# A change to a kernel

A Trainium2 kernel in Tile for eight cores. Each change is traced through the code before it is run; then its result is given, and at the end why.

## The inputs

From the reference program:

~~~python
D_MODEL = 1024
BATCH = 1
SEQ = 256
DEPTH = 2
CHUNK = 64
N_MIXERS = 2
N_SSM_LAYERS = (DEPTH + N_MIXERS - 1) // N_MIXERS
N_ATTN_LAYERS = DEPTH // N_MIXERS
SSM_GROUP = 16
SSM_GROUPS = D_MODEL // SSM_GROUP
SSM_STATE = 64
DT_MIN = 1e-3
DT_MAX = 1e-1
DIFF_HEAD_DIM = 64
DIFF_HEADS = D_MODEL // (2 * DIFF_HEAD_DIM)
V_HEAD_DIM = 2 * DIFF_HEAD_DIM
ROPE_THETA = 10000.0
Q_BLOCK = 128
N_EXPERT_GROUPS = 4
EXPERTS_PER_GROUP = 8
TOP_K = 2
D_EXPERT = D_MODEL // 4
EPS = 1e-6
kernel_name = "hybrid_s5_diffattn_hiermoe_stream"
_drawn_inputs = setup_float32
def setup_float32(seed: int = 0) -> dict:
    key = jax.random.key(0)
    ks = jax.random.split(key, 32)
    f32 = jnp.float32
    def nrm(k, shape, scale):
        return jax.random.normal(k, shape, f32) * scale
    NA, NB, L = N_SSM_LAYERS, N_ATTN_LAYERS, DEPTH
    G, P, HG = SSM_GROUPS, SSM_STATE, SSM_GROUP
    NG, NE, F = N_EXPERT_GROUPS, EXPERTS_PER_GROUP, D_EXPERT
    D = D_MODEL
    n_idx = jnp.arange(P, dtype=f32)
    return {
        'x': nrm(ks[0], (BATCH, SEQ, D), 1.0),
        'norm_mix_g': 1.0 + nrm(ks[1], (L, D), 0.02),
        'norm_ffn_g': 1.0 + nrm(ks[2], (L, D), 0.02),
        'final_norm_g': 1.0 + nrm(ks[3], (D,), 0.02),
        'ssm_w_in': nrm(ks[4], (NA, D, D), D ** -0.5),
        'ssm_lam_re': -0.5 + nrm(ks[5], (NA, G, P), 0.01),
        'ssm_lam_im': math.pi * n_idx + nrm(ks[6], (NA, G, P), 0.01),
        'ssm_log_dt': jax.random.uniform(ks[7], (NA, G), f32, math.log(DT_MIN), math.log(DT_MAX)),
        'ssm_b_re': nrm(ks[8], (NA, G, P, HG), (0.5 / HG) ** 0.5),
        'ssm_b_im': nrm(ks[9], (NA, G, P, HG), (0.5 / HG) ** 0.5),
        'ssm_c_re': nrm(ks[10], (NA, G, HG, P), (0.5 / P) ** 0.5),
        'ssm_c_im': nrm(ks[11], (NA, G, HG, P), (0.5 / P) ** 0.5),
        'ssm_d': nrm(ks[12], (NA, D), 1.0),
        'ssm_w_glu': nrm(ks[13], (NA, D, 2 * D), D ** -0.5),
        'attn_w_qkv': nrm(ks[14], (NB, D, 3 * D), D ** -0.5),
        'attn_lambda_q1': nrm(ks[15], (NB, DIFF_HEAD_DIM), 0.1),
        'attn_lambda_k1': nrm(ks[16], (NB, DIFF_HEAD_DIM), 0.1),
        'attn_lambda_q2': nrm(ks[17], (NB, DIFF_HEAD_DIM), 0.1),
        'attn_lambda_k2': nrm(ks[18], (NB, DIFF_HEAD_DIM), 0.1),
        'attn_subln_g': 1.0 + nrm(ks[19], (NB, V_HEAD_DIM), 0.02),
        'attn_w_o': nrm(ks[20], (NB, D, D), D ** -0.5),
        'moe_w_router_group': nrm(ks[21], (L, D, NG), D ** -0.5),
        'moe_b_router_group': nrm(ks[22], (L, NG), 0.01),
        'moe_w_router_expert': nrm(ks[23], (L, D, NG, NE), D ** -0.5),
        'moe_b_router_expert': nrm(ks[24], (L, NG, NE), 0.01),
        'moe_w_gate': nrm(ks[25], (L, NG, NE, D, F), D ** -0.5),
        'moe_w_up': nrm(ks[26], (L, NG, NE, D, F), D ** -0.5),
        'moe_w_down': nrm(ks[27], (L, NG, NE, F, D), F ** -0.5),
    }
def setup_float32(seed=0):
    import zlib
    import numpy as np
    out = dict(_drawn_inputs(seed))
    spreads = {}
    factors = {'final_norm_g': 3.013, 'ssm_lam_re': 8.0, 'attn_subln_g': 3.108}
    for name, (base, spread) in spreads.items():
        noise = np.random.default_rng([zlib.crc32(name.encode()), seed]).standard_normal(out[name].shape)
        drawn = base * np.exp(spread * noise) if base else spread * noise
        out[name] = __import__('jax').numpy.asarray(drawn.astype(out[name].dtype))
    for name, factor in factors.items():
        out[name] = (out[name] * factor).astype(out[name].dtype)
    return out
def setup_inputs():
    return {k: jnp.asarray(v).astype(jnp.bfloat16) for k, v in setup_float32(0).items()}
~~~

## The kernel

This version passes the check below. Parts that the changes do not touch are left out, as marked.

~~~python
import math
import numpy as np
import ml_dtypes
from concourse import mybir
import concourse.bass as bass
F32 = mybir.dt.float32
BF = mybir.dt.bfloat16
AF = mybir.ActivationFunctionType
ALU = mybir.AluOpType
AX = mybir.AxisListType
G8 = [list(range(8))]
C8 = ("core_a", "core_b", "hbm")
EPS = 1e-6
MAGIC = 12582912.0
LAMBDA_INIT = 0.8 - 0.6 * math.exp(-0.3)
def input_shard_spec():
    grp = (None, C8, None)
    return {
        "ssm_w_in": (None, None, C8),
        "ssm_lam_re": grp,
        "ssm_lam_im": grp,
        "ssm_log_dt": (None, C8),
# ... lines 23 to 32 left out
def _constants():
    bf = ml_dtypes.bfloat16
    ident = np.eye(128, dtype=np.float32)
    perm = np.zeros((128, 128), np.float32)
# ... lines 37 to 40 left out
    cos = np.tile(np.cos(ang), (4, 1))
# ... lines 42 to 46 left out
    c1 = np.concatenate([ident, np.tile(steps[None], (128, 1)), perm, mask], 1).astype(bf)
    f2 = np.concatenate([cos, sins], 1) * np.float32(64 ** -0.25)
    return c1, np.ascontiguousarray(f2.astype(np.float32))
def kernel(tc, ins, outs):
# ... lines 51 to 53 left out
    V, A, PE, GP, SP = nc.vector, nc.scalar, nc.tensor, nc.gpsimd, nc.sync
# ... lines 55 to 57 left out
    SYNC = mybir.DependencyInfo(mybir.DependencyClass.Sync, mybir.DependencyReason.DATA)
    H = [slice(0, 128), slice(128, 256)]
    with tc.sbuf_pool(name="sb", bufs=1) as sb, tc.sbuf_pool(name="wk", bufs=2) as wk, \
# ... lines 61 to 63 left out
        def T(name, shape, dt=BF):
            return cur[0].tile(shape, dt, name=name)
        def K4(shape, dt=BF):
            return k4.tile(shape, dt, name="k4", tag="k4")
        def W(n, s, d=F32):
            return wk.tile(s, d, name=n, tag=n)
        psum = [None]
        def P(shape, dt=F32):
            return psum[0].tile(shape, dt, name="ps", tag="b")
        gates = [None]
        def load(dst, src):
            i = SP.dma_start(out=dst, in_=src)
            if gates[0] is not None:
                tc.add_manual_dep(i.ins, gates[0].ins.name, SYNC, reason="load gate")
            return i
        def bc(ap, axis, shape):
            return ap.unsqueeze(axis).to_broadcast(shape)
        epst = T("epst", [128, 1], F32); onef = T("onef", [128, 1], F32); warm1 = T("warm1", [128, 1], F32)
# ... lines 82 to 101 left out
        lamv = T("lamv", [128, 4, 64])
# ... lines 103 to 122 left out
            def later(dst, src):
                smalls.append((dst, src))
            def some(n):
                for dst, src in smalls[:n]:
                    SP.dma_start(out=dst, in_=src)
                del smalls[:n]
# ... lines 129 to 143 left out
        ident, steps = c1t[:, 0:128], c1t[:, 128:169]
        perm, amask = c1t[:, 169:297], c1t[:, 297:425]
        rcos, rsin = f2t[:, 0:256], f2t[:, 256:512]
        wgu = [[None] * 4, [None] * 4]
        wdn = [None, None]
        def load_gu(l, e, parts=(0, 1)):
            slot = (4 * l + e) % 6
            if wgu[l][e] is None:
                wgu[l][e] = sb.tile([128, 2, 8, 256], BF, name=f"wgu{slot}", tag=f"wgu{slot}")
            for s in parts:
                load(wgu[l][e][:, s], ins[("moe_w_gate", "moe_w_up")[s]][l, 0, e].rearrange("(k p) f -> p k f", p=128))
        def load_dn(l, es):
            if wdn[l] is None:
                wdn[l] = sb.tile([128, 4, 2, 1024], BF, name="wdn", tag="wdn")
            for e in es:
                load(wdn[l][:, e], ins["moe_w_down"][l, 0, e].rearrange("(f p) d -> p f d", p=128))
# ... lines 160 to 170 left out
        def warm(n):
            for _ in range(n):
                PE.matmul(wbank[:, 0:256], lhsT=wz[:, 0:128], rhs=wz[:], start=True, stop=True)
        def collective(dsts, n):
            return tc.collective(replica_groups=G8, shared_outs=[d[:] for d in dsts], sems=n)
        def send(cc, i, dst, src, kind="repeat", pat="R p f -> S p R f"):
            inc = cc.remote_dma_broadcast_einops(dst, src, remote_sem=cc.sems[i], **{kind: pat})
            cc.wait_inc(cc.sems[i], inc, acquire=[dst])
        wbank = warmp.tile([128, 512], F32, name="wbank")
# ... lines 180 to 184 left out
        vec = T("vec", [128, 5], F32)
        dskf, gown = vec[:, 0:1], vec[:, 1:4]
        wrg = T("wrg", [128, 2, 36], F32)
        sublf = T("sublf", [128, 1], F32)
        lamp = T("lamp", [128, 2, 64], F32); lams = T("lams", [128, 2], F32); nlam = T("nlam", [128, 1], F32)
        with tc.psum_pool(name="ps1", bufs=3) as p1, tc.psum_pool(name="pss", bufs=1) as pss, \
# ... lines 191 to 193 left out
            BX = T("BX", [128, 2, 8, 4, 2, 16]); CX = T("CX", [128, 2, 8, 4, 2, 16])
            KT = T("KT", [128, 8, 128]); CTm = T("CTm", [128, 2, 4, 2, 16]); r8 = T("r8", [128, 2, 4, 32], F32)
# ... lines 196 to 224 left out
            def powm(t, c, m0):
                return t[:, c, :, m0:m0 + 8].rearrange("p i m -> p m i").unsqueeze(3).to_broadcast(S8)
            S_ps = pss.tile([128, 4, 512], F32, name="S_ps")
# ... lines 228 to 263 left out
            BT = T("BT", [128, 2, 8, 128])
            def bt_transposes(c):
                pt = P([128, 8, 128], BF)
                for m in range(8):
                    PE.transpose(pt[:, m], BX[:, c, m].rearrange("p i q h -> p (i q h)"), ident)
                return pt
# ... lines 270 to 328 left out
            def cx(c, q):
                y2 = (ya, yb)[c]
                s = slice(q * 64, q * 64 + 64)
                V.tensor_tensor(CX[s, c, :, :, q], y2[s, 0], y2[s, 1], ALU.subtract if c == 0 else ALU.add)
# ... lines 333 to 337 left out
            SC = S_ps[:, :, 0:64].rearrange("p i (c n) -> p c i n", c=2)
            S2 = [128, 2, 4, 32]
            rc2 = bc(rcs, 1, S2)
            mA = T("mA", S2, F32); mB = T("mB", S2, F32); v2 = T("v2", S2, F32); z2 = T("z2", S2, F32)
            V.tensor_tensor(mA[:], SC, rc2, ALU.mult)
            V.tensor_tensor(mB[:, 0], SC[:, 1], rs2[:, 0], ALU.mult)
            V.tensor_tensor(mB[:, 1], SC[:, 0], rs2[:, 1], ALU.mult)
            cx(0, 0)
            V.tensor_tensor(v2[:], mA[:], mB[:], ALU.add)
            cx(0, 1)
            V.tensor_tensor_scan(out=z2[:].rearrange("p c i n -> p (c i n)"), data0=r8[:].rearrange("p c i n -> p (c i n)"),
                                 data1=v2[:].rearrange("p c i n -> p (c i n)"), initial=0.0, op0=ALU.mult, op1=ALU.add)
            nA = T("nA", S2, F32); nB = T("nB", S2, F32); Sr = T("Sr", S2)
            cx(1, 0)
# ... lines 352 to 354 left out
            cx(1, 1)
            V.tensor_tensor(Sr[:], nA[:], nB[:], ALU.add)
            pk = P([128, 8, 32])
            for i in range(4):
                for m in range(8):
                    for c in range(2):
                        PE.matmul(pk[32 * i:32 * i + 32, m], lhsT=BX[:, c, m, i].rearrange("p q h -> p (q h)"), rhs=CTm[:, c, i].rearrange("p q h -> p (q h)"),
                                  start=(c == 0), stop=(c == 1), tile_position=(0, 32 * i))
            for i in range(4):
                s = slice(32 * i, 32 * i + 32)
                A.copy(KT[s, :, s], pk[s])
            for l in range(2):
                GP.tensor_scalar(wrg[:, l], wr[:, l], gown[:, 1 + l:2 + l], None, ALU.mult)
            warm(4)
            py = P([128, 32, 8])
            pyf = py[:].rearrange("p n j -> p (n j)")
            PE.matmul(pyf, lhsT=diagD[:], rhs=uhf, start=True, stop=False)
            PE.matmul(pyf, lhsT=diagD[:], rhs=ul[:], start=False, stop=False)
            for m in range(8):
                PE.matmul(py[:, :, m:8], lhsT=KT[:, m], rhs=uh[:, :, 0:8 - m], start=False, stop=False)
            for c in range(2):
                for j in range(8):
                    for i in range(4):
                        PE.matmul(py[32 * i:32 * i + 32, 1:32, j], lhsT=CX[:, c, j, i].rearrange("p q h -> p (q h)"), rhs=Sr[:, c, i, 0:31],
                                  start=False, stop=False, tile_position=(0, 32 * i))
            PE.matmul(pyf[:, 0:256], lhsT=wz[:, 0:128], rhs=wz[:], start=False, stop=True)
            for h in range(2):
                A.activation(out=gT[:, H[h]], in_=pyf[:, H[h]], func=AF.Gelu_apprx_tanh)
            pt = P([128, 256], BF)
            for a in range(2):
                PE.transpose(pt[:, H[a]], xown[:, a], ident)
            warm(10)
            V.tensor_copy(xo[:], pt[:])
            V.tensor_scalar(xog[:], xo[:], gown[:, 1:2], None, ALU.mult)
            V.tensor_scalar(gh0[:], gown[:, 1:2], 0.5, None, ALU.mult)
        with tc.psum_pool(name="ps2", bufs=7) as p2, tc.sbuf_pool(name="s2", bufs=1) as s2:
            psum[0] = p2
            cur[0] = s2
            def partials(xo32, l, h, pl):
                sq = W("sqo", [128, 128])
                A.activation(out=sq[:], in_=xo32[:, H[h]], func=AF.Square)
                if pl is None:
                    pl = P([128, 2, 64])
                PE.matmul(pl[:, h, 0:1], lhsT=sq[:], rhs=onef[:], start=True, stop=True)
                if l is not None:
                    PE.matmul(pl[:, h, 1:37], lhsT=xo32[:, H[h]], rhs=wrg[:, l], start=True, stop=True)
                return pl
            def send_partials(cc, i, p, pl):
                V.tensor_copy(p.lp[:], pl[:, :, 0:p.n])
                send(cc, i, p.lall[:].rearrange("p r a n -> p r (a n)"), p.lp[:].rearrange("p a n -> p (a n)"))
            def rstd(nm, lall, n):
                lsum = T(f"lsum{nm}", [128, 2, n], F32)
                V.tensor_reduce(out=lsum[:].rearrange("p a n -> p (a n)"), in_=lall[:].rearrange("p r a n -> p (a n) r"), axis=AX.X, op=ALU.add)
                rt = T(f"rt{nm}", [128, 2], F32)
                A.activation(out=rt[:], in_=lsum[:, :, 0], func=AF.Sqrt, bias=epst[:])
                V.reciprocal(rt[:], rt[:])
                return lsum, rt
            def bcast_rt(rt):
                pb = P([128, 256])
                for a in range(2):
                    mi = PE.matmul(pb[:, H[a]], lhsT=rt[:, a:a + 1].to_broadcast([128, 128]), rhs=identf[:], start=True, stop=True)
                return pb, mi
            class Pub:
                pass
            def publication(nm, n):
                p = Pub()
                p.nm, p.n = nm, n
                p.hT = K4([128, 8, 256])
                p.lall = sb.tile([128, 8, 2, n], F32, name=f"lall{nm}")
                p.lp = T(f"lp{nm}", [128, 2, n], F32)
                p.xb = T(f"xb{nm}", [128, 2, 128])
                return p
            wqkv = sb.tile([128, 8, 3, 128], BF, name="wqkv")
            w_o = sb.tile([128, 8, 128], BF, name="w_o")
            def gu(l, e, hT, mid=None):
                pg = P([128, 2, 256]); pu_ = P([128, 2, 256])
                first = None
                for hs in (H if e == 0 else [slice(0, 256)]):
                    for s, pp in enumerate((pg, pu_)):
                        for f in range(2):
                            for k in range(8):
                                mi = PE.matmul(pp[:, f, hs], lhsT=wgu[l][e][:, s, k, f * 128:(f + 1) * 128], rhs=hT[:, k, hs], start=(k == 0), stop=(k == 7))
                                first = first or mi
                        if mid is not None and s == 0:
                            mid()
                            mid = None
                return (pg, pu_), first
            def moe_start(l, pub, mid):
                pgu, gates[0] = gu(l, 0, pub.hT, mid)
                return pgu
            pidv = nc.vector.partition_id()
            gall = K4([128, 8, 256])
            pm0 = publication("m0", 37)
            x1 = T("x1", [128, 256], F32)
            with collective([gall, pm0.hT, pm0.lall], 5) as cc:
                for h in range(2):
                    send(cc, 3 + h, gall[:, :, H[h]], gT[:, H[h]])
                pvl = P([128, 256]); pgt = P([128, 256])
                tg = T("tg", [128, 256], F32); tv = T("tv", [128, 256], F32)
                for h in range(2):
                    for k in range(8):
                        PE.matmul(pgt[:, H[h]], lhsT=wglu[:, k, 1], rhs=gall[:, k, H[h]], start=(k == 0), stop=(k == 7))
                    for k in range(8):
                        PE.matmul(pvl[:, H[h]], lhsT=wglu[:, k, 0], rhs=gall[:, k, H[h]], start=(k == 0), stop=(k == 7))
                    A.activation(out=tg[:, H[h]], in_=pgt[:, H[h]], func=AF.Tanh, scale=0.5)
                    V.scalar_tensor_tensor(out=tv[:, H[h]], in0=tg[:, H[h]], scalar=1.0, in1=pvl[:, H[h]], op0=ALU.add, op1=ALU.mult)
                    V.scalar_tensor_tensor(out=pm0.xb[:, h], in0=tv[:, H[h]], scalar=gh0[:], in1=xog[:, H[h]], op0=ALU.mult, op1=ALU.add)
                    V.scalar_tensor_tensor(out=x1[:, H[h]], in0=tv[:, H[h]], scalar=0.5, in1=xo[:, H[h]], op0=ALU.mult, op1=ALU.add)
                    send(cc, h, pm0.hT[:, :, H[h]], pm0.xb[:, h])
                pl = partials(x1, 0, 0, None)
                def finish_m0():
                    partials(x1, 0, 1, pl)
                    send_partials(cc, 2, pm0, pl)
                def loads_m0():
                    load_gu(0, 2)
                    load_gu(0, 3)
                    load_dn(0, range(4))
                    qv = ins["attn_w_qkv"][0].rearrange("(k p) (s c) -> p k s c", p=128, s=3)
                    for s in range(3):
                        load(wqkv[:, :, s], qv[:, :, s, bass.ds(pid * 128, 128)])
                    load(f2t[:], f2d[:, :])
                    load(w_o[:], ins["attn_w_o"][0].rearrange("(k p) c -> p k c", p=128))
                    load_gu(1, 0)
                gu0 = moe_start(0, pm0, finish_m0)
                loads_m0()
            def moe(l, pub, gu0, extra=lambda: None):
                hT = pub.hT
                hid = [None] * 4
                pgu = [gu0, None, None, None]
                lsum, rt = rstd(f"m{l}", pub.lall, 37)
                pgu[1], _ = gu(l, 1, hT)
                pb, _ = bcast_rt(rt)
                lg = W("lg", [128, 2, 36])
                V.tensor_tensor(lg[:], lsum[:, :, 1:37], bc(rt[:], 2, [128, 2, 36]), ALU.mult)
                gm = W("gm", [128, 2]); gl = W("gl", [128, 2, 4]); gb = W("gb", [128, 2, 4]); gbm = W("gbm", [128, 2]); oh = W("oh", [128, 2, 4])
                gs = W("gs", [128, 2]); gw = W("gw", [128, 2])
                V.tensor_tensor(gb[:], lg[:, :, 0:4], bc(brg[:, l], 1, [128, 2, 4]), ALU.add)
                V.tensor_reduce(out=gm[:], in_=lg[:, :, 0:4], axis=AX.X, op=ALU.max, negate=True)
                V.tensor_reduce(out=gbm[:], in_=gb[:], axis=AX.X, op=ALU.max)
                V.tensor_tensor(oh[:], gb[:], bc(gbm[:], 2, [128, 2, 4]), ALU.is_ge)
                for a in range(2):
                    A.activation(out=gl[:, a], in_=lg[:, a, 0:4], func=AF.Exp, bias=gm[:, a:a + 1], accum_out=gs[:, a:a + 1])
                el = W("el", [128, 2, 4, 8]); bs = W("bs", [128, 2, 4, 8]); es = W("es", [128, 2, 8]); bse = W("bse", [128, 2, 8])
                ohb = bc(oh[:], 3, [128, 2, 4, 8])
                V.tensor_tensor(el[:], lg[:, :, 4:36].rearrange("p a (g e) -> p a g e", g=4), ohb, ALU.mult)
                V.tensor_tensor(bs[:, 0], bre[:, l].rearrange("p (g e) -> p g e", g=4), bc(oh[:, 0], 2, [128, 4, 8]), ALU.mult)
                V.tensor_reduce(out=es[:], in_=el[:].rearrange("p a g e -> p a e g"), axis=AX.X, op=ALU.add)
                V.tensor_tensor(bs[:, 1], bre[:, l].rearrange("p (g e) -> p g e", g=4), bc(oh[:, 1], 2, [128, 4, 8]), ALU.mult)
                em = W("em", [128, 2]); ep = W("ep", [128, 2, 8]); esm = W("esm", [128, 2])
                V.tensor_reduce(out=em[:], in_=es[:], axis=AX.X, op=ALU.max, negate=True)
                for a in range(2):
                    A.activation(out=ep[:, a], in_=es[:, a], func=AF.Exp, bias=em[:, a:a + 1], accum_out=esm[:, a:a + 1])
                V.tensor_reduce(out=bse[:], in_=bs[:].rearrange("p a g e -> p a e g"), axis=AX.X, op=ALU.add)
                V.reciprocal(gs[:], gs[:])
                V.tensor_tensor(gl[:], gl[:], oh[:], ALU.mult)
                V.tensor_tensor(gs[:], gs[:], rt[:], ALU.mult)
                V.tensor_reduce(out=gw[:], in_=gl[:], axis=AX.X, op=ALU.add)
                ohg = W("ohg", [128, 2, 4]); tk = W("tk", [128, 2, 8]); m8 = W("m8", [128, 2, 8])
                V.reciprocal(esm[:], esm[:])
                V.tensor_tensor(gw[:], gw[:], gs[:], ALU.mult)
                for a in range(2):
                    V.scalar_tensor_tensor(out=bse[:, a], in0=ep[:, a], scalar=esm[:, a:a + 1], in1=bse[:, a], op0=ALU.mult, op1=ALU.add)
                V.tensor_tensor(ohg[:], oh[:], bc(gw[:], 2, [128, 2, 4]), ALU.mult)
                for a in range(2):
                    V.max(out=m8[:, a], in_=bse[:, a])
                ts = W("ts", [128, 2])
                for a in range(2):
                    V.scalar_tensor_tensor(out=tk[:, a], in0=bse[:, a], scalar=m8[:, a, 1:2], in1=ep[:, a], op0=ALU.is_ge, op1=ALU.mult, accum_out=ts[:, a:a + 1])
                V.reciprocal(ts[:], ts[:])
                cmb = W("cmb", [128, 2, 4, 8])
                for a in range(2):
                    V.scalar_tensor_tensor(out=cmb[:, a], in0=bc(tk[:, a], 1, [128, 4, 8]), scalar=ts[:, a:a + 1], in1=bc(ohg[:, a], 2, [128, 4, 8]), op0=ALU.mult, op1=ALU.mult)
                cown = W("cown", [128, 2, 4], BF)
                V.tensor_copy(cown[:], cmb[:].rearrange("p a g e -> p a (g e)")[:, :, bass.ds(pidv * 4, 4)])
                rb = T(f"rbm{l}", [128, 256], F32)
                A.copy(rb[:], pb[:])
                extra()
                cbs = W("cbs", [128, 4, 256], BF)
                def bcast_comb():
                    for e2 in range(2):
                        pc = P([128, 2, 256])
                        for j in range(2):
                            for a in range(2):
                                PE.matmul(pc[:, j, H[a]], lhsT=cown[:, a, 2 * e2 + j:2 * e2 + j + 1].to_broadcast([128, 128]), rhs=ident, start=True, stop=True)
                        A.copy(cbs[:, 2 * e2:2 * e2 + 2], pc[:])
                gsb = [None] * 4; sgb = [None] * 4; sub = [None] * 4
                def act_gate(e):
                    gsb[e] = W("gs_", [128, 2, 256], BF); sgb[e] = W("sg", [128, 2, 256], BF)
                    V.tensor_tensor(gsb[e][:], pgu[e][0][:], bc(rb[:], 1, [128, 2, 256]), ALU.mult)
                    A.activation(out=sgb[e][:], in_=gsb[e][:], func=AF.Silu)
                def act_up(e):
                    sub[e] = W("su", [128, 2, 256], BF)
                    V.tensor_tensor(sub[e][:], pgu[e][1][:], sgb[e][:], ALU.mult)
                def act_comb(e):
                    hid[e] = T(f"hid{l}_{e}", [128, 2, 256])
                    V.tensor_tensor(hid[e][:], sub[e][:], bc(cbs[:, e], 1, [128, 2, 256]), ALU.mult)
                pgu[2], _ = gu(l, 2, hT)
                act_gate(0)
# ... lines 553 to 559 left out
                act_gate(2)
                act_up(2)
                act_comb(2)
                act_gate(3)
                act_up(3)
                act_comb(3)
                return hid
            def lambda_full():
                V.tensor_scalar(sublf[:], vec[:, 4:5], 1.0 - LAMBDA_INIT, None, ALU.mult)
                V.tensor_tensor(lamp[:, 0], lamv[:, 0], lamv[:, 1], ALU.mult)
                V.tensor_tensor(lamp[:, 1], lamv[:, 2], lamv[:, 3], ALU.mult)
                V.tensor_reduce(out=lams[:], in_=lamp[:], axis=AX.X, op=ALU.add)
                A.activation(out=lams[:], in_=lams[:], func=AF.Exp)
                V.scalar_tensor_tensor(out=nlam[:], in0=lams[:, 1:2], scalar=-LAMBDA_INIT, in1=lams[:, 0:1], op0=ALU.add, op1=ALU.subtract)
            hid = moe(0, pm0, gu0, lambda_full)
            def sum_slots(rv):
                ps = P([128, 128])
                for r in range(8):
                    PE.matmul(ps[:], lhsT=ident, rhs=rv[:, r], start=(r == 0), stop=(r == 7))
                return ps
            def evac(pd):
                part = W("part", [128, 8, 128], BF)
                A.copy(part[:, 0:4], pd[0][:])
                V.tensor_copy(part[:, 4:8], pd[1][:])
                return part
            pa = publication("a", 1)
            x2 = T("x2", [128, 256], F32)
            x1g = T("x1g", [128, 256], F32)
            GP.tensor_scalar(x1g[:], x1[:], gown[:, 0:1], None, ALU.mult)
            rvs = [T(f"rv0_{h}", [128, 8, 128]) for h in range(2)]
            pqk = [None]; pv = [None]
            def qk_half(h):
                if h == 0:
                    pqk[0] = P([128, 2, 256]); pv[0] = P([128, 2, 128])
                for s in range(2):
                    for k in range(8):
                        PE.matmul(pqk[0][:, s, H[h]], lhsT=wqkv[:, k, s], rhs=pa.hT[:, k, H[h]], start=(k == 0), stop=(k == 7))
            def v_half(h):
                for k in range(8):
                    PE.matmul(pv[0][:, h], lhsT=pa.hT[:, k, H[h]], rhs=wqkv[:, k, 2], start=(k == 0), stop=(k == 7))
            def down_t(h, es, pd):
                for e in es:
                    for d in range(8):
                        for f in range(2):
                            PE.matmul(pd[d // 4][:, d % 4], lhsT=wdn[0][:, e, f, d * 128:(d + 1) * 128], rhs=hid[e][:, f, H[h]],
                                      start=(e == 0 and f == 0 and d % 4 == 0), stop=(e == 3 and f == 1 and d % 4 == 3), skip_group_check=True)
            def x2_half(cc, h):
                ps = sum_slots(rvs[h])
                V.scalar_tensor_tensor(out=pa.xb[:, h], in0=ps[:], scalar=gown[:, 0:1], in1=x1g[:, H[h]], op0=ALU.mult, op1=ALU.add)
                V.tensor_tensor(x2[:, H[h]], ps[:], x1[:, H[h]], ALU.add)
                send(cc, 2 + h, pa.hT[:, :, H[h]], pa.xb[:, h])
            with collective(rvs + [pa.hT, pa.lall], 5) as cc:
                pds = [[P([128, 4, 128]) for _ in range(2)] for _ in range(2)]
                down_t(0, range(4), pds[0])
                part = evac(pds[0])
                send(cc, 0, rvs[0][:], part[:], "rearrange", "R p S f -> S p R f")
                down_t(1, range(3), pds[1])
                x2_half(cc, 0)
                down_t(1, [3], pds[1])
                part = evac(pds[1])
                send(cc, 1, rvs[1][:], part[:], "rearrange", "R p S f -> S p R f")
                pl = partials(x2, None, 0, None)
                qk_half(0)
                x2_half(cc, 1)
                pl = partials(x2, None, 1, pl)
                send_partials(cc, 4, pa, pl)
                v_half(0)
                qk_half(1)
                v_half(1)
            _, rt = rstd("a", pa.lall, 1)
            pb, gates[0] = bcast_rt(rt)
            load_gu(1, 1)
            load_gu(1, 2)
            load_gu(1, 3)
            rc = T("rc", [128, 2, 256], F32)
            V.tensor_tensor(rc[:, 0], rcos, pb[:], ALU.mult)
            V.tensor_tensor(rc[:, 1], rsin, pb[:], ALU.mult)
            vs = T("vs", [128, 2, 128])
            qkb = T("qkb", [128, 2, 256])
            A.copy(qkb[:], pqk[0][:])
            for a in range(2):
                A.activation(out=vs[:, a], in_=pv[0][:, a], func=AF.Copy, scale=rt[:, a:a + 1])
            pqp = P([128, 2, 256])
            PE.matmul(pqp[:].rearrange("p a t -> p (a t)"), lhsT=perm, rhs=qkb[:].rearrange("p a t -> p (a t)"), start=True, stop=True)
            r1 = T("r1", [128, 2, 256]); r2 = T("r2", [128, 2, 256]); qk = T("qk", [128, 2, 256])
            V.tensor_tensor(r1[:], pqk[0][:], bc(rc[:, 0], 1, [128, 2, 256]), ALU.mult)
            V.tensor_tensor(r2[:], pqp[:], bc(rc[:, 1], 1, [128, 2, 256]), ALU.mult)
            V.tensor_tensor(qk[:], r1[:], r2[:], ALU.add)
            oT = T("oT", [128, 2, 128])
            mx = T("mx", [128, 2, 2], F32); sm = T("sm", [128, 2, 2], F32); ex = T("ex", [128, 2, 2, 256])
            psc = {}
            for a in range(2):
                nk = (a + 1) * 128
                for c in range(2):
                    cs = slice(c * 64, c * 64 + 64)
                    psc[a, c] = P([128, 256])
                    PE.matmul(psc[a, c][:, 0:nk], lhsT=qk[cs, 0, H[a]], rhs=qk[cs, 1, 0:nk], start=True, stop=False, tile_position=(c * 64, 0))
                    PE.matmul(psc[a, c][:, a * 128:nk], lhsT=ident, rhs=amask, start=False, stop=True)
            for a in range(2):
                nk = (a + 1) * 128
                for c in range(2):
                    V.tensor_reduce(out=mx[:, a, c:c + 1], in_=psc[a, c][:, 0:nk], axis=AX.X, op=ALU.max, negate=True)
                for c in range(2):
                    A.activation(out=ex[:, a, c, 0:nk], in_=psc[a, c][:, 0:nk], func=AF.Exp, scale=1.0, bias=mx[:, a, c:c + 1], accum_out=sm[:, a, c:c + 1])
            A.activation(out=warm1[:], in_=epst[:], func=AF.Sqrt)
            os_ = T("os", [128, 2], F32)
            o32 = T("o32", [128, 2, 128], F32)
            for a in range(2):
                nk = (a + 1) * 128
                V.reciprocal(sm[:, a], sm[:, a])
                V.tensor_tensor(sm[:, a, 1:2], sm[:, a, 1:2], nlam[:], ALU.mult)
                ptt = P([128, 2, 2, 128], BF)
                for c in range(2):
                    for b in range(a + 1):
                        PE.transpose(ptt[:, c, b], ex[:, a, c, H[b]], ident)
                exT = T(f"exT{a}", [128, 2, 2, 128])
                V.tensor_copy(exT[:, :, 0:a + 1], ptt[:, :, 0:a + 1])
                po = P([128, 2, 128])
                for c in range(2):
                    for b in range(a + 1):
                        PE.matmul(po[:, c], lhsT=exT[:, c, b], rhs=vs[:, b], start=(b == 0), stop=(b == a))
                oc = T(f"oc{a}", [128, 128], F32)
                A.activation(out=oc[:], in_=po[:, 0], func=AF.Copy, scale=sm[:, a, 0:1])
                V.scalar_tensor_tensor(out=o32[:, a], in0=po[:, 1], scalar=sm[:, a, 1:2], in1=oc[:], op0=ALU.mult, op1=ALU.add)
                A.activation(out=oc[:], in_=o32[:, a], func=AF.Square, scale=128 ** -0.5, accum_out=os_[:, a:a + 1])
            A.activation(out=os_[:], in_=os_[:], func=AF.Sqrt, bias=epst[:])
            V.reciprocal(os_[:], os_[:])
            on = T("on", [128, 2, 128])
            oall = K4([128, 8, 256])
            pm1 = publication("m1", 37)
            x3 = T("x3", [128, 256], F32)
            x2g = T("x2g", [128, 256], F32)
            GP.tensor_scalar(x2g[:], x2[:], gown[:, 2:3], None, ALU.mult)
            with collective([oall, pm1.hT, pm1.lall], 5) as cc:
                poT = P([128, 2, 128], BF)
                for a in range(2):
                    V.tensor_scalar(on[:, a], o32[:, a], os_[:, a:a + 1], None, ALU.mult)
                    PE.transpose(poT[:, a], on[:, a], ident)
                    V.tensor_scalar(oT[:, a], poT[:, a], sublf[:, 0:1], None, ALU.mult)
                    send(cc, a, oall[:, :, H[a]], oT[:, a])
                pm = P([128, 256])
                for h in range(2):
                    for k in range(8):
                        PE.matmul(pm[:, H[h]], lhsT=w_o[:, k], rhs=oall[:, k, H[h]], start=(k == 0), stop=(k == 7))
                    V.scalar_tensor_tensor(out=pm1.xb[:, h], in0=pm[:, H[h]], scalar=gown[:, 2:3], in1=x2g[:, H[h]], op0=ALU.mult, op1=ALU.add)
                    V.tensor_tensor(x3[:, H[h]], pm[:, H[h]], x2[:, H[h]], ALU.add)
                    send(cc, 2 + h, pm1.hT[:, :, H[h]], pm1.xb[:, h])
                pl = partials(x3, 1, 0, None)
                def finish_m1():
                    partials(x3, 1, 1, pl)
                    send_partials(cc, 4, pm1, pl)
                gu0 = moe_start(1, pm1, finish_m1)
                load_dn(1, range(4))
            hid = moe(1, pm1, gu0)
            x3r = T("x3r", [128, 2, 128], F32)
            for a in range(2):
                px = P([128, 128])
                PE.matmul(px[:], lhsT=x3[:, H[a]], rhs=identf[:], start=True, stop=True)
                A.copy(x3r[:, a], px[:])
            rvs = [T(f"rv1_{h}", [128, 8, 128]) for h in range(2)]
            rr = [T(f"rr{h}", [128, 8, 65], F32) for h in range(2)]
# ... lines 721 to 725 left out
            with collective(rvs + rr, 4) as cc:
                def final_half(h):
                    ps = sum_slots(rvs[h])
                    V.tensor_tensor(x4[:, h], ps[:], x3r[:, h], ALU.add)
                    sq = W("sqf", [128, 128])
                    A.activation(out=sq[:], in_=x4[:, h], func=AF.Square, scale=1.0 / 32, accum_out=pay[:, h, 64:65])
                    V.tensor_tensor(pay[:, h, 0:64].bitcast(BF), x4[:, h], gfr[:], ALU.mult)
                    send(cc, 2 + h, rr[h][:], pay[:, h])
                for h in range(2):
                    pd = [P([128, 512]) for _ in range(2)]
                    for e in range(4):
                        if h == 1 and e == 2:
                            final_half(0)
                        for f in range(2):
                            for dh in range(2):
                                PE.matmul(pd[dh][:], lhsT=hid[e][:, f, H[h]], rhs=wdn[1][:, e, f, dh * 512:(dh + 1) * 512], start=(e == 0 and f == 0), stop=(e == 3 and f == 1))
                    part = W("part", [128, 8, 128], BF)
                    A.copy(part[:, 0:4], pd[0][:].rearrange("p (s c) -> p s c", s=4))
                    V.tensor_copy(part[:, 4:8], pd[1][:].rearrange("p (s c) -> p s c", s=4))
                    send(cc, h, rvs[h][:], part[:], "rearrange", "R p S f -> S p R f")
                final_half(1)
                for h in range(2):
                    V.tensor_reduce(out=rf[:, h:h + 1], in_=rr[h][:, :, 64], axis=AX.X, op=ALU.add)
                    A.activation(out=rf[:, h:h + 1], in_=rf[:, h:h + 1], func=AF.Sqrt, bias=epst[:])
                    V.reciprocal(rf[:, h:h + 1], rf[:, h:h + 1])
# ... lines 751 to 755 left out
~~~

## The check

Each version is built for the chip and then run in the instruction-level simulator with its race detector on. The run must end, and the outputs must be finite and agree with the reference within bounds. A version can fail by a data race, a semaphore race, a deadlock, NaN or inf, wrong values, a read of memory that it has not written, or a refusal by the build. The simulator fills memory that was never written with NaN and refuses most reads of bytes that still belong to an earlier tile. Tile gives a tile its slot at its first write; tiles of one tag take their slots in the order in which the code first writes them, while other ready work may be reordered; a deadlock over slots is found when the kernel is built. The race detector takes semaphore waits and drains, with what follows from them, as order. Queue order serves between TensorE's matmuls and transposes, except in the row-tile case below; on another engine it does not order a compute instruction's write after an earlier compute instruction's read, whatever the distance. It also counts as data races, when nothing orders them, two engines on one PSUM bank and 32-partition quadrant, reads included; two matmuls from different row tiles of one tiling mode into one bank and quadrant; and two Pool instructions in which different Q7 cores both read or both write the same 16 partitions, the cores being counted from each operand's start partition. A wait on an engine's compute instruction covers its earlier compute instructions. Most reads of SBUF or PSUM bytes last written under another tensor's name are refused, padding included.

## Change 1, to the kernel above

~~~diff
--- before.py
+++ after.py
@@ -387,6 +387,10 @@
             V.tensor_copy(xo[:], pt[:])
             V.tensor_scalar(xog[:], xo[:], gown[:, 1:2], None, ALU.mult)
             V.tensor_scalar(gh0[:], gown[:, 1:2], 0.5, None, ALU.mult)
+            V.tensor_scalar(sublf[:], vec[:, 4:5], 1.0 - LAMBDA_INIT, None, ALU.mult)
+            V.tensor_tensor(lamp[:, 0], lamv[:, 0], lamv[:, 1], ALU.mult)
+            V.tensor_tensor(lamp[:, 1], lamv[:, 2], lamv[:, 3], ALU.mult)
+            V.tensor_reduce(out=lams[:], in_=lamp[:], axis=AX.X, op=ALU.add)
         with tc.psum_pool(name="ps2", bufs=7) as p2, tc.sbuf_pool(name="s2", bufs=1) as s2:
             psum[0] = p2
             cur[0] = s2
@@ -430,6 +434,7 @@
                 pg = P([128, 2, 256]); pu_ = P([128, 2, 256])
                 first = None
                 for hs in (H if e == 0 else [slice(0, 256)]):
+                    first = None
                     for s, pp in enumerate((pg, pu_)):
                         for f in range(2):
                             for k in range(8):
@@ -477,13 +482,15 @@
                     load_gu(1, 0)
                 gu0 = moe_start(0, pm0, finish_m0)
                 loads_m0()
-            def moe(l, pub, gu0, extra=lambda: None):
+            def moe(l, pub, gu0, extra=lambda: None, extra2=lambda: None):
                 hT = pub.hT
                 hid = [None] * 4
                 pgu = [gu0, None, None, None]
                 lsum, rt = rstd(f"m{l}", pub.lall, 37)
                 pgu[1], _ = gu(l, 1, hT)
                 pb, _ = bcast_rt(rt)
+                rb = T(f"rbm{l}", [128, 256], F32)
+                A.copy(rb[:], pb[:])
                 lg = W("lg", [128, 2, 36])
                 V.tensor_tensor(lg[:], lsum[:, :, 1:37], bc(rt[:], 2, [128, 2, 36]), ALU.mult)
                 gm = W("gm", [128, 2]); gl = W("gl", [128, 2, 4]); gb = W("gb", [128, 2, 4]); gbm = W("gbm", [128, 2]); oh = W("oh", [128, 2, 4])
@@ -504,6 +511,7 @@
                 V.tensor_reduce(out=em[:], in_=es[:], axis=AX.X, op=ALU.max, negate=True)
                 for a in range(2):
                     A.activation(out=ep[:, a], in_=es[:, a], func=AF.Exp, bias=em[:, a:a + 1], accum_out=esm[:, a:a + 1])
+                extra()
                 V.tensor_reduce(out=bse[:], in_=bs[:].rearrange("p a g e -> p a e g"), axis=AX.X, op=ALU.add)
                 V.reciprocal(gs[:], gs[:])
                 V.tensor_tensor(gl[:], gl[:], oh[:], ALU.mult)
@@ -526,9 +534,6 @@
                     V.scalar_tensor_tensor(out=cmb[:, a], in0=bc(tk[:, a], 1, [128, 4, 8]), scalar=ts[:, a:a + 1], in1=bc(ohg[:, a], 2, [128, 4, 8]), op0=ALU.mult, op1=ALU.mult)
                 cown = W("cown", [128, 2, 4], BF)
                 V.tensor_copy(cown[:], cmb[:].rearrange("p a g e -> p a (g e)")[:, :, bass.ds(pidv * 4, 4)])
-                rb = T(f"rbm{l}", [128, 256], F32)
-                A.copy(rb[:], pb[:])
-                extra()
                 cbs = W("cbs", [128, 4, 256], BF)
                 def bcast_comb():
                     for e2 in range(2):
@@ -563,15 +568,13 @@
                 act_gate(3)
                 act_up(3)
                 act_comb(3)
+                extra2()
                 return hid
-            def lambda_full():
-                V.tensor_scalar(sublf[:], vec[:, 4:5], 1.0 - LAMBDA_INIT, None, ALU.mult)
-                V.tensor_tensor(lamp[:, 0], lamv[:, 0], lamv[:, 1], ALU.mult)
-                V.tensor_tensor(lamp[:, 1], lamv[:, 2], lamv[:, 3], ALU.mult)
-                V.tensor_reduce(out=lams[:], in_=lamp[:], axis=AX.X, op=ALU.add)
+            def lambda_exp():
                 A.activation(out=lams[:], in_=lams[:], func=AF.Exp)
+            def lambda_end():
                 V.scalar_tensor_tensor(out=nlam[:], in0=lams[:, 1:2], scalar=-LAMBDA_INIT, in1=lams[:, 0:1], op0=ALU.add, op1=ALU.subtract)
-            hid = moe(0, pm0, gu0, lambda_full)
+            hid = moe(0, pm0, gu0, lambda_exp, lambda_end)
             def sum_slots(rv):
                 ps = P([128, 128])
                 for r in range(8):
@@ -579,8 +582,8 @@
                 return ps
             def evac(pd):
                 part = W("part", [128, 8, 128], BF)
-                A.copy(part[:, 0:4], pd[0][:])
-                V.tensor_copy(part[:, 4:8], pd[1][:])
+                V.tensor_copy(part[:, 0:4], pd[0][:])
+                A.copy(part[:, 4:8], pd[1][:])
                 return part
             pa = publication("a", 1)
             x2 = T("x2", [128, 256], F32)
@@ -594,6 +597,19 @@
                 for s in range(2):
                     for k in range(8):
                         PE.matmul(pqk[0][:, s, H[h]], lhsT=wqkv[:, k, s], rhs=pa.hT[:, k, H[h]], start=(k == 0), stop=(k == 7))
+            qkb = T("qkb", [128, 2, 256])
+            r1 = T("r1", [128, 2, 256], F32); r2 = T("r2", [128, 2, 256], F32); qk = T("qk", [128, 2, 256])
+            pqp = [None]
+            def rope_copy(h):
+                A.copy(qkb[:, :, H[h]], pqk[0][:, :, H[h]])
+                V.tensor_tensor(r1[:, :, H[h]], pqk[0][:, :, H[h]], bc(rcos[:, H[h]], 1, [128, 2, 128]), ALU.mult)
+            def rope_mix(h):
+                if h == 0:
+                    pqp[0] = P([128, 2, 256])
+                for s in range(2):
+                    PE.matmul(pqp[0][:, s, H[h]], lhsT=perm, rhs=qkb[:, s, H[h]], start=True, stop=True)
+                V.tensor_tensor(r2[:, :, H[h]], pqp[0][:, :, H[h]], bc(rsin[:, H[h]], 1, [128, 2, 128]), ALU.mult)
+                V.tensor_tensor(r1[:, :, H[h]], r1[:, :, H[h]], r2[:, :, H[h]], ALU.add)
             def v_half(h):
                 for k in range(8):
                     PE.matmul(pv[0][:, h], lhsT=pa.hT[:, k, H[h]], rhs=wqkv[:, k, 2], start=(k == 0), stop=(k == 7))
@@ -623,67 +639,68 @@
                 x2_half(cc, 1)
                 pl = partials(x2, None, 1, pl)
                 send_partials(cc, 4, pa, pl)
+                rope_copy(0)
                 v_half(0)
+                rope_mix(0)
                 qk_half(1)
+                rope_copy(1)
                 v_half(1)
             _, rt = rstd("a", pa.lall, 1)
             pb, gates[0] = bcast_rt(rt)
             load_gu(1, 1)
             load_gu(1, 2)
             load_gu(1, 3)
-            rc = T("rc", [128, 2, 256], F32)
-            V.tensor_tensor(rc[:, 0], rcos, pb[:], ALU.mult)
-            V.tensor_tensor(rc[:, 1], rsin, pb[:], ALU.mult)
             vs = T("vs", [128, 2, 128])
-            qkb = T("qkb", [128, 2, 256])
-            A.copy(qkb[:], pqk[0][:])
+            mx = T("mx", [128, 2, 2], F32); sm = T("sm", [128, 2, 2], F32); ex = T("ex", [128, 2, 2, 256])
+            rw = T("rw", [128, 2], F32); os_ = T("os", [128, 2], F32); e2 = T("e2", [128, 2], F32)
+            at = T("at", [128, 2, 256]); atT = T("atT", [128, 2, 2, 128]); oT = T("oT", [128, 2, 128])
+            sqa = T("sqa", [128, 128])
+            psc = [None, None]; po = [None, None]
+            def scale_qk(h):
+                V.tensor_tensor(qk[:, :, H[h]], r1[:, :, H[h]], bc(pb[:, H[h]], 1, [128, 2, 128]), ALU.mult)
+            def scores(a):
+                nk = (a + 1) * 128
+                psc[a] = P([128, 2, 256])
+                for c in range(2):
+                    PE.matmul(psc[a][:, c, a * 128:nk], lhsT=ident, rhs=amask, start=(c == 0), stop=False, skip_group_check=True)
+                for c in range(2):
+                    cs = slice(c * 64, c * 64 + 64)
+                    PE.matmul(psc[a][:, c, 0:nk], lhsT=qk[cs, 0, H[a]], rhs=qk[cs, 1, 0:nk], start=False, stop=True, tile_position=(c * 64, 0), skip_group_check=True)
+            def softmax(a):
+                nk = (a + 1) * 128
+                V.tensor_reduce(out=mx[:, a], in_=psc[a][:, :, 0:nk], axis=AX.X, op=ALU.max, negate=True)
+                for c in (1, 0):
+                    A.activation(out=ex[:, a, c, 0:nk], in_=psc[a][:, c, 0:nk], func=AF.Exp, scale=1.0, bias=mx[:, a, c:c + 1], accum_out=sm[:, a, c:c + 1])
+            def mix(a):
+                nk = (a + 1) * 128
+                V.reciprocal(rw[:, a:a + 1], sm[:, a, 1:2])
+                V.scalar_tensor_tensor(out=rw[:, a:a + 1], in0=rw[:, a:a + 1], scalar=nlam[:, 0:1], in1=sm[:, a, 0:1], op0=ALU.mult, op1=ALU.mult)
+                V.scalar_tensor_tensor(out=at[:, a, 0:nk], in0=ex[:, a, 1, 0:nk], scalar=rw[:, a:a + 1], in1=ex[:, a, 0, 0:nk], op0=ALU.mult, op1=ALU.add)
+                V.scalar_tensor_tensor(out=e2[:, a:a + 1], in0=sm[:, a, 0:1], scalar=EPS, in1=sm[:, a, 0:1], op0=ALU.mult, op1=ALU.mult)
+                ptt = P([128, 2, 128], BF)
+                for b in range(a + 1):
+                    PE.transpose(ptt[:, b], at[:, a, H[b]], ident)
+                V.tensor_copy(atT[:, a, 0:a + 1], ptt[:, 0:a + 1])
+                po[a] = P([128, 128])
+                for b in range(a + 1):
+                    PE.matmul(po[a][:], lhsT=atT[:, a, b], rhs=vs[:, b], start=(b == 0), stop=(b == a))
+            def norm(a):
+                A.activation(out=sqa[:], in_=po[a][:], func=AF.Square, scale=128 ** -0.5, accum_out=os_[:, a:a + 1])
+                A.activation(out=os_[:, a:a + 1], in_=os_[:, a:a + 1], func=AF.Sqrt, bias=e2[:, a:a + 1])
+                V.reciprocal(os_[:, a:a + 1], os_[:, a:a + 1])
+            scale_qk(0)
+            scores(0)
             for a in range(2):
                 A.activation(out=vs[:, a], in_=pv[0][:, a], func=AF.Copy, scale=rt[:, a:a + 1])
-            pqp = P([128, 2, 256])
-            PE.matmul(pqp[:].rearrange("p a t -> p (a t)"), lhsT=perm, rhs=qkb[:].rearrange("p a t -> p (a t)"), start=True, stop=True)
-            r1 = T("r1", [128, 2, 256]); r2 = T("r2", [128, 2, 256]); qk = T("qk", [128, 2, 256])
-            V.tensor_tensor(r1[:], pqk[0][:], bc(rc[:, 0], 1, [128, 2, 256]), ALU.mult)
-            V.tensor_tensor(r2[:], pqp[:], bc(rc[:, 1], 1, [128, 2, 256]), ALU.mult)
-            V.tensor_tensor(qk[:], r1[:], r2[:], ALU.add)
-            oT = T("oT", [128, 2, 128])
-            mx = T("mx", [128, 2, 2], F32); sm = T("sm", [128, 2, 2], F32); ex = T("ex", [128, 2, 2, 256])
-            psc = {}
-            for a in range(2):
-                nk = (a + 1) * 128
-                for c in range(2):
-                    cs = slice(c * 64, c * 64 + 64)
-                    psc[a, c] = P([128, 256])
-                    PE.matmul(psc[a, c][:, 0:nk], lhsT=qk[cs, 0, H[a]], rhs=qk[cs, 1, 0:nk], start=True, stop=False, tile_position=(c * 64, 0))
-                    PE.matmul(psc[a, c][:, a * 128:nk], lhsT=ident, rhs=amask, start=False, stop=True)
-            for a in range(2):
-                nk = (a + 1) * 128
-                for c in range(2):
-                    V.tensor_reduce(out=mx[:, a, c:c + 1], in_=psc[a, c][:, 0:nk], axis=AX.X, op=ALU.max, negate=True)
-                for c in range(2):
-                    A.activation(out=ex[:, a, c, 0:nk], in_=psc[a, c][:, 0:nk], func=AF.Exp, scale=1.0, bias=mx[:, a, c:c + 1], accum_out=sm[:, a, c:c + 1])
+            rope_mix(1)
+            softmax(0)
+            scale_qk(1)
+            scores(1)
+            mix(0)
+            softmax(1)
             A.activation(out=warm1[:], in_=epst[:], func=AF.Sqrt)
-            os_ = T("os", [128, 2], F32)
-            o32 = T("o32", [128, 2, 128], F32)
-            for a in range(2):
-                nk = (a + 1) * 128
-                V.reciprocal(sm[:, a], sm[:, a])
-                V.tensor_tensor(sm[:, a, 1:2], sm[:, a, 1:2], nlam[:], ALU.mult)
-                ptt = P([128, 2, 2, 128], BF)
-                for c in range(2):
-                    for b in range(a + 1):
-                        PE.transpose(ptt[:, c, b], ex[:, a, c, H[b]], ident)
-                exT = T(f"exT{a}", [128, 2, 2, 128])
-                V.tensor_copy(exT[:, :, 0:a + 1], ptt[:, :, 0:a + 1])
-                po = P([128, 2, 128])
-                for c in range(2):
-                    for b in range(a + 1):
-                        PE.matmul(po[:, c], lhsT=exT[:, c, b], rhs=vs[:, b], start=(b == 0), stop=(b == a))
-                oc = T(f"oc{a}", [128, 128], F32)
-                A.activation(out=oc[:], in_=po[:, 0], func=AF.Copy, scale=sm[:, a, 0:1])
-                V.scalar_tensor_tensor(out=o32[:, a], in0=po[:, 1], scalar=sm[:, a, 1:2], in1=oc[:], op0=ALU.mult, op1=ALU.add)
-                A.activation(out=oc[:], in_=o32[:, a], func=AF.Square, scale=128 ** -0.5, accum_out=os_[:, a:a + 1])
-            A.activation(out=os_[:], in_=os_[:], func=AF.Sqrt, bias=epst[:])
-            V.reciprocal(os_[:], os_[:])
+            norm(0)
+            mix(1)
             on = T("on", [128, 2, 128])
             oall = K4([128, 8, 256])
             pm1 = publication("m1", 37)
@@ -693,7 +710,9 @@
             with collective([oall, pm1.hT, pm1.lall], 5) as cc:
                 poT = P([128, 2, 128], BF)
                 for a in range(2):
-                    V.tensor_scalar(on[:, a], o32[:, a], os_[:, a:a + 1], None, ALU.mult)
+                    if a == 1:
+                        norm(1)
+                    V.tensor_scalar(on[:, a], po[a][:], os_[:, a:a + 1], None, ALU.mult)
                     PE.transpose(poT[:, a], on[:, a], ident)
                     V.tensor_scalar(oT[:, a], poT[:, a], sublf[:, 0:1], None, ALU.mult)
                     send(cc, a, oall[:, :, H[a]], oT[:, a])
~~~

### Trace

1. The hunks, in order.
   - The `lambda_full` arithmetic for `sublf`, `lamp`, `lams` moves to the end of the `ps1` block.
   - `gu` resets `first` per `hs`, which alters which matmul gates the loads.
   - `moe` gains `extra2`. The `rb` copy moves up, `extra()` moves behind the second Exp, and `extra2()` goes to the end.
   - `lambda_full` splits into `lambda_exp` and `lambda_end`.
   - `evac` swaps its two engines.
   - `rope_copy`, `rope_mix` are new, and `qkb`, `r1`, `r2`, `qk` move up. RoPE runs per half, before the rstd scale.
   - The attention block is rewritten. `psc[a]` is one `[128, 2, 256]` F32 tile in place of two tiles, the two softmaxes are combined before PV, and the norm is per half.
   - The `poT` loop reads `po[a]` and calls `norm(1)`.

2. Lambda. `lams` is written by the reduce in the `ps1` block, rewritten by `A.activation(out=lams[:], ..., func=AF.Exp)` in `extra()`, and read by `lambda_end`, which writes `nlam`. `mix` reads `nlam` later. Every name is written before its read, and the tiles were made before the `ps1` block. The loads of `vec` and `lamv` are in left-out lines, so nothing is concluded about them.

3. Gate. For e=0 the loop runs hs=0:128, then 128:256. After the second trip `first` is the matmul on `pp=pg, f=0, k=0, hs=H[1]`. It waits for `pm0.hT` half 1, sent before `moe_start`. Does a gated load feed that matmul? `load_gu(0, 2)`, `load_gu(0, 3)` and `load_gu(1, 0)` fill slots 2, 3 and 4; the matmul reads slot 0. `mid()` still runs on the first trip after s=0. No cycle arises.

4. `rb`. `pb` is written by `bcast_rt(rt)` just above, and `A.copy(rb[:], pb[:])` now follows it. The ACT copy sits ahead of Exp work and waits only for the PE. In `evac` both engines may read PSUM and write SBUF, and the banks `pd[0]` and `pd[1]` differ. Legal.

5. RoPE halves. `rope_copy(0)` reads `pqk[0][:, :, 0:128]`, written by `qk_half(0)`. `qk_half(1)` then writes columns 128:256 of the same bank. Could ACT or DVE reads meet those PE writes? The tile is one tensor, and Tile serialises same-bank pairs of different engines. `A.copy` and the `V.tensor_tensor` into `r1` are likewise two engines on one bank and fall under the same serialisation. In `rope_mix(h)` each `start=True` clears bits of the `pqp` bank only, and no sum in it is continued, so the first half's data stay. Half 1's `rope_mix(1)` reads `qkb[:, s, H[1]]`, written by `rope_copy(1)`. `rcos` and `rsin` come from `load(f2t[:], f2d[:, :])` in `loads_m0`.

6. Slots of the 7-bank pool. At `scores(0)` the live tiles are `pv`, `pqp`, `pb` and `psc[0]`; `pqk` ended with `rope_copy(1)`. At `scores(1)`, `pqp` has its last read in `rope_mix(1)`, and `pb` its last in `scale_qk(1)`. At `mix(0)`: `psc[1]`, `ptt`, `po[0]`. At the collective: `po[0]`, `po[1]`, `poT`, and `pm` behind them. In the earlier collective, `pds[1]` (2), `pl`, `pqk`, `ps`, `pqp`, `pv` come to at most 7, and the `pds[1]` reads precede. No slot deadlock is seen.

7. Softmax algebra. `mix` forms `rw = (1/sm1)·nlam·sm0` and `at = ex1·rw + ex0`, which is sm0 times the wanted weights. `e2 = sm0·EPS·sm0`, and `norm` takes sqrt(mean(po²) + EPS·sm0²). The factor sm0 cancels in `po·os_`. `at` for a=0 is written on 0:128 only, and only `H[0]` is transposed. The values agree.

8. `has_written` in `scores(a)`. `psc[a]` is 2·256·4 = 2048 bytes, one full bank. For a=0: the mask with c=0 has `start=True`, clears the bank and writes columns 0:128. The mask with c=1 has `start=False`, finds bits clear at 256:384 and overwrites. The two score matmuls then add. For a=1: masks at 128:256 and 384:512; scores cover 0:256 and 256:512, overwriting the clear columns and adding on the masked ones. The PSUM page of the Trainium skill states this rule element by element, so the flags are right.

9. Row tiles. The score lines are `cs = slice(c * 64, c * 64 + 64)` and `PE.matmul(psc[a][:, c, 0:nk], lhsT=qk[cs, 0, H[a]], rhs=qk[cs, 1, 0:nk], start=False, ..., tile_position=(c * 64, 0), ...)`. With a=0:
   - c=0: rows 0-63, tile (0, 0), output partitions 0-127, bytes 0-511 of the bank.
   - c=1: rows 64-127, tile (64, 0), output partitions 0-127, bytes 1024-1535 of the same bank.

   Both contract 64 rows onto 128 output columns, so they share one tiling mode. The columns are disjoint; does that separate them? The PSUM page of the Trainium skill says different row tiles may not access one bank at the same time, and that software must order them; the guard is bank × quadrant, not address.

10. Is there an order between those two? They are consecutive on the TensorE queue, with no instruction of another engine between. The second needs only `qk`, already ready for the first, and no semaphore wait stands between them. Tile gives two TensorE instructions queue order only, which does not hold across row tiles of one tiling mode. The mask matmuls precede both and cannot stand between. With a=1 the same pair repeats on `psc[1]`, 256 columns each. Before the change, `psc[a, c] = P([128, 256])` gave each row tile its own bank, as no two live tiles share one; that separation is what the change removed. All four quadrants are hit.

11. Remaining places. `norm(1)` inside the collective writes `os_[:, 1:2]` before `on[:, 1]` reads it. `V.tensor_scalar(on[:, a], po[a][:], ...)` takes one PSUM input, as is legal. `scale_qk` reads `r1` in SBUF and `pb` in PSUM, again one PSUM input. `softmax` reads both halves of one bank by DVE, then ACT, ordered through `mx`.

12. Weighing. The pair in `scores` lacks an order on every schedule, since no wait is made between these two neighbouring TensorE instructions. No build refusal, deadlock or earlier unwritten read was found. The forecast is a data race, first met at `scores(0)`, between the c=0 and c=1 score matmuls in the bank of `psc[0]`.

Verdict before the run: it fails with a data race (chance of passing: 4 in 100).

### Result

The version failed with a data race.

~~~text
concourse.bass_interp.WorkerRaceCondition: Worker process crashed during simulation: 2 (exit code 1), 3 (exit code 1), 4 (exit code 1), 5 (exit code 1), 6 (exit code 1), 8 (exit code 1)
Worker 2 raised bass_rust.PsumBankConflict: PSUM bank conflict (core 1): PE WRITE(ps_1312) and the earlier PE WRITE(ps_1312) both use PSUM bank 7, partitions 0-31, and nothing orders them: the earlier instruction is PE instruction #1380 and engine PE is only synchronized with PE instructions through #1374. PSUM collision: two Tensor Engine matmuls from different row tiles (stationary operands at SBUF partitions 0 and 64, tiling mode 64x128) write the same PSUM bank quadrant (partitions 0-127 and 0-127) without ordering. The PE array runs different row tiles of one tiling mode concurrently; on  [cut]
Prior Instruction I-1315 :  PE Matmult out=[dt.float32@ps_1312_set:[[512, 128], [1, 128]]] in=[dt.bfloat16@qk_1043_set+256:[[512, 64], [1, 128]], dt.bfloat16@qk_1043_set:[[512, 64], [1, 128]]] start_tensor_calc=False stop_tensor_calc=True tile_size=(64, 128) tile_position=(0, 0) ldweights=False  layer=timed_kernel
Current Instruction I-1316 :  PE Matmult out=[dt.float32@ps_1312_set+256:[[512, 128], [1, 128]]] in=[dt.bfloat16@qk_1043_set+33024:[[512, 64], [1, 128]], dt.bfloat16@qk_1043_set+32768:[[512, 64], [1, 128]]] start_tensor_calc=False stop_tensor_calc=True tile_size=(64, 128) tile_position=(64, 0) ldweights=False  layer=timed_kernel
Prior Instruction Traceback:
File "kernel.py", line 692, in kernel
scores(0)
File "kernel.py", line 668, in scores
PE.matmul(psc[a][:, c, 0:nk], lhsT=qk[cs, 0, H[a]], rhs=qk[cs, 1, 0:nk], start=False, stop=True, tile_position=(c * 64, 0), skip_group_check=True)
~~~

## Trying a fix

Steps 9 and 10 found it: I-1315 and I-1316 are the `scores(0)` pair, tile positions (0, 0) and (64, 0), in `ps_1312`, bank 7, with PE synchronized only through #1374. Here each score matmul's row tile gets its own bank; `scores(1)` has the same slip.

~~~diff
--- before.py
+++ after.py
@@ -661,15 +661,16 @@
             def scores(a):
                 nk = (a + 1) * 128
-                psc[a] = P([128, 2, 256])
+                psc[a] = [P([128, 256]) for _ in range(2)]
                 for c in range(2):
-                    PE.matmul(psc[a][:, c, a * 128:nk], lhsT=ident, rhs=amask, start=(c == 0), stop=False, skip_group_check=True)
+                    PE.matmul(psc[a][c][:, a * 128:nk], lhsT=ident, rhs=amask, start=True, stop=False, skip_group_check=True)
                 for c in range(2):
                     cs = slice(c * 64, c * 64 + 64)
-                    PE.matmul(psc[a][:, c, 0:nk], lhsT=qk[cs, 0, H[a]], rhs=qk[cs, 1, 0:nk], start=False, stop=True, tile_position=(c * 64, 0), skip_group_check=True)
+                    PE.matmul(psc[a][c][:, 0:nk], lhsT=qk[cs, 0, H[a]], rhs=qk[cs, 1, 0:nk], start=False, stop=True, tile_position=(c * 64, 0), skip_group_check=True)
             def softmax(a):
                 nk = (a + 1) * 128
-                V.tensor_reduce(out=mx[:, a], in_=psc[a][:, :, 0:nk], axis=AX.X, op=ALU.max, negate=True)
+                for c in range(2):
+                    V.tensor_reduce(out=mx[:, a, c:c + 1], in_=psc[a][c][:, 0:nk], axis=AX.X, op=ALU.max, negate=True)
                 for c in (1, 0):
-                    A.activation(out=ex[:, a, c, 0:nk], in_=psc[a][:, c, 0:nk], func=AF.Exp, scale=1.0, bias=mx[:, a, c:c + 1], accum_out=sm[:, a, c:c + 1])
+                    A.activation(out=ex[:, a, c, 0:nk], in_=psc[a][c][:, 0:nk], func=AF.Exp, scale=1.0, bias=mx[:, a, c:c + 1], accum_out=sm[:, a, c:c + 1])
             def mix(a):
                 nk = (a + 1) * 128
~~~

The two score matmuls write two live tiles, hence two banks, for both values of `a`. Each mask clears its own bank, so scores add on masked columns and overwrite the rest. At `scores(0)` the pool holds `pv`, `pqp`, `pb` and two score tiles, five of seven; later counts are lower. The main risk is a fault after `scores(0)` that the race hid, such as values or the moved lambda reads. Chance of passing: 85 in 100.

The patched version passed the check.

The pass confirms that one bank per row tile removes the conflict in `scores`; the patched version was not run on a chip. The patch cures the fault. It gives up the one-bank `psc[a]` and its single reduce. "Later counts are lower" holds only within the attention block: in `moe(1, ...)`, the tiles of `gu(l, 0)`, `gu(l, 1)` and `gu(l, 2)` take six slots before `act_gate(0)` reads any.

## Why change 1 failed

The deciding rule is on the PSUM page of the Trainium skill: different row tiles of one tiling mode may not write one bank and quadrant unordered, disjoint columns notwithstanding. The original lines were protected by `psc[a, c] = P([128, 256])`. The fault is not only the detector's: the same page reports error 1004 measured for such writes at four or more fp32 columns per matmul, and here there are 128 (not run on a chip with this kernel).

The trace in hindsight. The forecast was right. Steps 9 and 10 decided it, and they hold: one bank, two row tiles, no wait between neighbours on the TensorE queue.

Step 2 left open the loads of `vec` and `lamv`, which stand in left-out lines. The failing version reached simulation, so no build refusal or slot deadlock stood in its way, as step 6 held. The patched version differs only in `scores` and `softmax`, so its pass bears out, for the simulator, the moved lambda work, the gate, the RoPE halves and the norm algebra together; no run tested these hunks alone. Step 8's flag argument for the shared bank was not tested to the end, since the patch gives each c its own `start=True`.

To carry over. When a change merges PSUM tiles into one, check whether matmuls of one tiling mode with different `tile_position` rows now write the same bank and quadrant with no wait to order them. Disjoint columns and TensorE queue order do not separate different row tiles of one tiling mode in one bank and quadrant.
